# A change to a kernel

A Trainium2 kernel in raw Bass. Each change is traced through the code before it is run; then its result is given, and at the end why.

## The inputs

From the reference program:

~~~python
D_MODEL = 1024
BATCH = 1
SEQ = 512
DEPTH = 1
N_MEM = 256
MIX_WIDTH = D_MODEL
DA_WIDTH = MIX_WIDTH // 2
CV_WIDTH = MIX_WIDTH - DA_WIDTH
DA_HEADS = 4
DA_VDIM = DA_WIDTH // DA_HEADS
DA_QKDIM = DA_VDIM // 2
ROT_DIM = DA_QKDIM // 4
ROPE_THETA = 500000.0
Q_BLOCK = 128
CV_KERNEL = 31
X_HEADS = 4
X_HEAD_DIM = D_MODEL // X_HEADS
D_FF = 2816
FFN_KERNEL = 3
EPS = 1e-6
Q_COLS = DA_HEADS * 2 * DA_QKDIM
K_COLS = DA_HEADS * 2 * DA_QKDIM
V_COLS = DA_HEADS * DA_VDIM
CV_COLS = 2 * CV_WIDTH
IN_COLS = Q_COLS + K_COLS + V_COLS + CV_COLS
SB_HEADS = 8
SB_HEAD_DIM = 128
SB_WIDTH = SB_HEADS * SB_HEAD_DIM
SB_BLOCK = 128
GDN_HEADS = 8
GDN_HEAD_DIM = 128
GDN_WIDTH = GDN_HEADS * GDN_HEAD_DIM
GDN_CONV = 4
GDN_CHUNK = 64
PEER_HEADS = 8
PEER_N_KEYS = 128
PEER_N_EXPERTS = PEER_N_KEYS * PEER_N_KEYS
PEER_D_KEY = 256
PEER_HALF = PEER_D_KEY // 2
PEER_TOPK = 16
PEER_TOKEN_BLOCK = 128
IN_WIDTH = 3 * SB_WIDTH + 3 * GDN_WIDTH + GDN_WIDTH + 2 * GDN_HEADS + 2 * D_MODEL
def setup_inputs(seed=0):
    out = dict(first_inputs(seed))
    for name, value in second_inputs(seed + 1).items():
        if name != "x":
            out[name + "_2"] = value
    return out
def setup_inputs(seed=0):
    import zlib
    import numpy as np
    out = dict(_drawn_inputs(seed))
    spreads = {}
    factors = {'subln_g': 3.09,
     'cv_ln_g': 3.518,
     'cv_ln_b': 3.933,
     'norm_cross_g': 8.0,
     'norm_mem_g': 7.666,
     'norm_ffn_g': 2.794,
     'mix_norm_w_2': 2.962,
     'sb_q_norm_w_2': 25.807,
     'sb_k_norm_w_2': 25.842,
     'gdn_out_norm_w_2': 15.914,
     'ffn_norm_w_2': 26.24}
    for name, (base, spread) in spreads.items():
        noise = np.random.default_rng([zlib.crc32(name.encode()), seed]).standard_normal(out[name].shape)
        drawn = base * np.exp(spread * noise) if base else spread * noise
        out[name] = __import__('jax').numpy.asarray(drawn.astype(out[name].dtype))
    for name, factor in factors.items():
        out[name] = (out[name] * factor).astype(out[name].dtype)
    return out
~~~

## The kernel

This version passes the check below. Parts that the changes do not touch are left out, as marked.

~~~python
import math
from contextlib import ExitStack
import numpy as np
import concourse.bass as bass
from concourse import mybir
P = 128
F32 = mybir.dt.float32
F32R = mybir.dt.float32r
U32 = mybir.dt.uint32
I32 = mybir.dt.int32
ALU = mybir.AluOpType
ACT = mybir.ActivationFunctionType
AX = mybir.AxisListType.X
D = 1024
S = 512
KB = D // P
TB = S // P
NMEM = 256
MB = NMEM // P
EPS = 1e-6
TAPS = 31
# ... lines 22 to 30 stand in the diff
_at = 0
for _name, _n in (("ident", P), ("ones", P), ("swap", P), ("causal", P), ("low", P), ("ups", P), ("upi", P),
                  ("levels", 7 * P), ("iota", P), ("invfreq", 1)):
    CONSTS[_name] = (_at, _n)
    _at += _n
N_CONST = _at
PARAMS = {}
_at = 0
for _name, _n in (("norm_mix", 8), ("norm_cross", 8), ("norm_mem", 8), ("norm_ffn", 8), ("norm_final", 8),
                  ("mix2", 8), ("ffn2", 8), ("subln", 1), ("cv_w", 4 * TAPS), ("cv_b", 4), ("ln_g", 4),
                  ("ln_b", 4), ("ffn_w", 44 * 3), ("sbq", 1), ("sbk", 1), ("gdn_w", 24 * 4), ("gdn_g", 1),
                  ("lam", 4 * 64), ("a_log", 8), ("dt", 8)):
    PARAMS[_name] = (_at, _n)
    _at += _n
N_PARAM = _at
TILE = {}
_at = 0
for _name, _n in (("ckv", 16), ("in_u", 8), ("in_qkv", 12), ("out", 8), ("cq", 8), ("co", 8), ("up", 44),
                  ("down", 22), ("sb_qkv", 24), ("gate_sb", 8), ("branch_sb", 8), ("ba", 1), ("gdn_qkv", 24),
                  ("z", 8), ("gate_gdn", 8), ("branch_gdn", 8), ("out2", 8), ("wq", 16), ("peer", 16 * GROUPS)):
    TILE[_name] = _at
# ... lines 52 to 54 left out
def constants():
# ... lines 56 to 78 left out
    put("iota", r[None, :])
# ... lines 80 to 95 left out
        self.eng, self.sems = eng, sems
        self.n = {}
        self.phase, self.me, self.others = 0, barrier_name, others
    def wait(self, name, k=1):
        self.n[name] = self.n.get(name, 0) + k
        self.eng.wait_ge(self.sems(name), self.n[name])
    def at(self, name, value):
        if value > 0:
            self.eng.wait_ge(self.sems(name), value)
# ... lines 105 to 113 left out
    def meet(self):
        self.arrive()
        for o in self.others:
            self.eng.wait_ge(self.sems(o), self.phase)
def build(nc, a, first=True, second=True):
    with ExitStack() as ctx:
        sem_of = {}
        def sems(name):
            if name not in sem_of:
                sem_of[name] = ctx.enter_context(nc.semaphore(name))
            return sem_of[name]
        def sb(name, shape, dt=F32, on=None):
            return (on or ctx).enter_context(nc.sbuf_tensor("sb_" + name, shape, dt))
        ps = [ctx.enter_context(nc.psum_tensor(f"bank{i}", [P, 512], F32)) for i in range(8)]
# ... lines 128 to 139 left out
        def C(name, i=0, n=None):
            o, w = CONSTS[name]
            return cst[:, o + i:o + i + (n or w)]
# ... lines 143 to 153 left out
        B = {}
# ... lines 155 to 159 left out
                          ("sin", [P, S], F32), ("pos", [P, S], I32), ("p", [P, 2, 2, S], F32),
                          ("att", [P, 2, S], F32), ("attT", [P, 2, S], F32), ("oT", [P, 4, S], F32)]),
            lambda: over([("qx", [P, 8, S], F32), ("px", [P, 2, NMEM], F32), ("pxT", [P, 2, MB, S], F32)]))))
        B.update(over([("zH", [P, FFB, S], F32R), ("zL", [P, FFB, S], F32R), ("uab", [P, 2, 2, S + 2], F32)]))
        B.update(over([("merged", [P, 8, S], F32)], (
            lambda: over([("sbq", [P, 8, S], F32)], (
                lambda: over([("sbk", [P, 8, S], F32), ("sbv", [P, 8, S], F32), ("sbvt", [P, TB, D], F32),
                              ("sbt", [P, 2, 1280], F32), ("Lp", [P, 1280], F32)]),
                lambda: over([("oH", [P, 8, S], F32R), ("oL", [P, 8, S], F32R)]))),
            lambda: over([("gq", [P, 8, S], F32)], (
                lambda: over([("gk", [P, 8, S], F32), ("gv", [P, 8, S], F32)], (
                    lambda: over([("gpad", [P, 4, S + 4], F32)]),
                    lambda: over([(f"gd{i}", [P, 4, P], F32) for i in range(10)] + [
                        ("state", [P, 8, P], F32), ("ga", [P, 10, TB, 8], F32)]))),
# ... lines 174 to 183 stand in the diff
                       ("pzL", [P, 2, 8, S], F32R)]))
        gates, acts = a["gates"], a["acts"]
        block = ctx.enter_context(nc.Block())
        W = a["weights"]
        ident, ones = C("ident"), C("ones")
        def freed(t):
            past = min(max(t - TILE["down"], 0), 22)
            return t // 2 - past // 2
        def tile_ready(E, t):
            E.eng.wait_ge(sems("tile_done"), t + 1)
        def emptied(E, t):
            E.eng.wait_ge(sems(f"bank_free{t % 2}"), freed(t) + 1)
        def empties(ins, t):
            ins.then_inc(sems(f"bank_free{t % 2}"), 1)
        def bank(t, w=S):
            return ps[t % 2][:, 0:w]
        def square(E, x, w=S):
# ... lines 201 to 203 left out
        def norm_act(E, groups, nk, src, nt=TB, split=False, squared=False, when=None, **_):
# ... lines 205 to 218 left out
        def sum_block(E, first, g=0, nt=TB):
# ... lines 220 to 228 left out
        def norm_pe(E, groups, nk, src, nt=TB, summed=False, **_):
# ... lines 230 to 235 left out
        def spread_pe(E, w=S):
# ... lines 237 to 241 left out
        def norm_dve(E, chain, groups, nk, src, gain, scale, nt=TB, split=None, dst=None, each="lo_ready"):
# ... lines 243 to 250 left out
        def root_dve(E, chain, groups, nk, scale, nt=TB):
# ... lines 252 to 254 left out
            v.tensor_scalar(st[:, 0, 0:m], ps[2][:, 0:m], scale, EPS, ALU.mult, ALU.add).then_inc(sems("var_ready"), 1)
            E.wait("std_ready")
            chain(v.reciprocal(st[:, 2, 0:m], st[:, 1, 0:m]))
            chain(v.tensor_tensor(st[:, 3, 0:m], st[:, 2, 0:m], st[:, 2, 0:m], ALU.mult))
            chain(v.tensor_tensor(st[:, 3, 0:m], st[:, 3, 0:m], st[:, 0, 0:m], ALU.mult))
            chain(v.tensor_scalar(st[:, 3, 0:m], st[:, 3, 0:m], -0.5, 1.5, ALU.mult, ALU.add))
            chain(v.tensor_tensor(st[:, 4, 0:m], st[:, 2, 0:m], st[:, 3, 0:m], ALU.mult))
        def diagonal(E, g, nt=TB):
            i = E.made("diag")
            E.at("rb_ready", i - 1)
            nc.vector.tensor_tensor(dg[:, i % 2, 0:nt * P].rearrange("p (a b) -> p a b", b=P),
                                    ident.unsqueeze(1).to_broadcast([P, nt, P]),
                                    st[:, 4, g * nt:(g + 1) * nt].unsqueeze(2).to_broadcast([P, nt, P]),
# ... lines 268 to 310 left out
        def hi_part(E, H, w=S):
# ... lines 312 to 314 left out
        def lo_part(E, what, w=S, name="lo_ready"):
            i, (H, L) = what
            E.wait("hi_ready")
            nc.vector.tensor_tensor(L, tmp[:, i % 4, 0:w], H.bitcast(F32), ALU.subtract).then_inc(sems(name), 1)
        HS = lambda g, k: (hH[:, k, :], hL[:, k, :])
        X = lambda g, k: xT[:, k, :]
# ... lines 321 to 341 left out
            "gdn": beside("gq", lambda g, k: PM("gdn_g"), 1.0 / P),
        }
        v = nc.vector
        act = nc.scalar
        offs = [0, 512, 896, 1152]
        qw = [S - P * kb for kb in range(TB)]
        sb_t = [B["sbt"][:, c, :] for c in range(2)]
        sb_a = [b[:].rearrange("p s t -> p (s t)")[:, 0:1280] for b in (sq, tmp)]
        G = [{}, {}]
        places = [B[f"gd{n}"][:] for n in range(10)] + [b[:, n, :].rearrange("p (x t) -> p x t", x=4)
                                                        for b in (sq, tmp) for n in range(4)]
        for n, name in enumerate(("kw", "vb", "er", "X", "LT", "aT", "T", "R", "N")):
            for c in range(2):
                G[c][name] = places[2 * n + c]
# ... lines 356 to 361 stand in the diff
            E.arrive()
            products("sb_qkv", 8, h_hi, h_lo, ready=parts_ready)
            def tiles_beside_norm(name, at=0, after=None):
                for b in range(8):
                    one_tile(TILE[name] + at + b, h_hi, h_lo, ready=lambda k: norm_beside_pe(E, b, k))
                    if after and b:
                        after(b - 1)
                if after:
                    after(7)
            def turn_values(b):
                emptied(E, TILE["sb_qkv"] + 16 + b)
                E.at("sbv_turned", b - 1)
                for t in range(TB):
                    mm = turn(ps[5 + b % 2][:, t * P:(t + 1) * P], B["sbv"][:, b, t * P:(t + 1) * P])
# ... lines 376 to 386 left out
            def sb_sums(h, kb):
# ... lines 388 to 391 left out
                mm = nc.tensor.matmul(ps[kb][:, 0:qw[kb]], C("low"), B["Lp"][:, offs[kb]:offs[kb] + qw[kb]],
# ... lines 393 to 416 left out
            products("gate_sb", 8, h_hi, h_lo)
            E.wait("sb_o_parts", 8)
            products("branch_sb", 8, lambda k: B["oH"][:, k, :], lambda k: B["oL"][:, k, :])
            E.arrive()
            products("ba", 1, h_hi, h_lo)
            emptied(E, TILE["ba"])
            for t in range(TB):
                mm = turn(ps[5][:, t * P:(t + 1) * P], tmp[:, 0, t * P:(t + 1) * P])
            mm.then_inc(sems("ba_turned"), 1)
            products("gdn_qkv", 8, h_hi, h_lo)
            E.wait("g_ready")
            pe.matmul(ps[6][:, 0:32], C("upi"), B["ga"][:, 1], start=True, stop=True)
# ... lines 429 to 432 left out
            for tb in range(TB):
                ts = slice(tb * P, (tb + 1) * P)
                E.at("gd_end", 2 * tb)
                for c in range(2):
                    g = G[c]
                    E.at("gd_setup", 2 * tb + c)
                    for x in range(4):
                        turn(ps[0][:, col(x)], B["gk"][:, 4 * c + x, ts])
                    for x in range(4):
                        mm = turn(ps[1][:, col(x)], B["gv"][:, 4 * c + x, ts])
# ... lines 443 to 451 left out
                for lv in range(LEVELS):
                    for c in range(2):
                        g = G[c]
                        E.wait("gd_N")
                        if lv == 0 and c == 1:
                            E.at("gd_setup", 2 * tb + 2)
                        if lv:
                            E.wait("gd_T")
                            E.at("gd_R", 14 * tb + 2 * (lv - 1) + c + 1)
# ... lines 461 to 487 left out
                    for x in range(4):
                        pe.matmul(ps[4 + c][:, col(x)], B["state"][:, 4 * c + x], g["er"][:, x], start=True, stop=False)
                        mm = pe.matmul(ps[4 + c][:, col(x)], g["X"][:, x], g["aT"][:, x], start=False, stop=True)
                    mm.then_inc(sems("gd_o"), 1)
                    for x in range(4):
                        mm = pe.matmul(ps[6 + c][:, col(x)], g["kw"][:, x], g["X"][:, x], start=True, stop=True)
                    mm.then_inc(sems("gd_S"), 1)
            E.arrive()
            tiles_beside_norm("z")
            products("gate_gdn", 8, h_hi, h_lo)
            E.eng.wait_ge(sems("gz_done"), 8)
            products("branch_gdn", 8, lambda k: B["goH"][:, k, :], lambda k: B["goL"][:, k, :])
            E.arrive()
# ... lines 501 to 513 stand in the diff
                mm.then_inc(sems("tk_scores"), 1)
            def turn_slots(tb):
# ... lines 516 to 532 stand in the diff
                for r in range(8):
                    i = 8 * j + r
                    E.eng.wait_ge(sems("gb_rows"), i + 1)
                    E.at("gb_copied", i - 3)
                    for x in range(4):
                        mm = pe.matmul(ps[2 + r % 4][:, x * P:(x + 1) * P], B["gated"][:, r % 4, x], B["onehot"][:, r % 4, x],
                                       start=True, stop=True)
                    mm.then_inc(sems("gb_product"), 1)
                    if r % 4 == 3:
                        one_tile(t0 + n, h_hi, h_lo)
                        n += 1
            E.arrive()
            def v_tile(t, z, group):
                one_tile(t, lambda k: B["pzH"][:, z, k, :], lambda k: B["pzL"][:, z, k, :],
                         ready=None if group is None else lambda k: E.at("pz_ready", 8 * group + k + 1))
            t0 += 8 * EARLY
            for g in range(LATE):
                for e in range(8):
                    one_tile(t0 + e, h_hi, h_lo)
# ... lines 552 to 554 left out
            for i in range(EARLY):
# ... lines 556 to 559 left out
        def second_act(E, eng, copy_tiles, squares_behind):
# ... lines 561 to 569 left out
            copy_tiles("sb_qkv", 8, lambda b: B["sbq"][:, b, :])
            for at, name, norm in ((8, "sbk", "sb_q"), (16, "sbv", "sb_k")):
                emptied(E, TILE["sb_qkv"] + at - 2)
                emptied(E, TILE["sb_qkv"] + at - 1)
                for b in range(8):
                    norm_beside_act(E, b, NORMS[norm]["src"])
                    copy_tiles("sb_qkv", 1, lambda _: B[name][:, b, :], at=at + b)
# ... lines 577 to 603 left out
            copy_tiles("gate_sb", 8, lambda b: B["merged"][:, b, :], func=ACT.Sigmoid)
            E.meet()
            copy_tiles("ba", 1, lambda b: tmp[:, 0, :])
# ... lines 607 to 615 left out
            for i in range(25):
# ... lines 617 to 625 left out
                if i < 24:
                    t = TILE["gdn_qkv"] + i
# ... lines 628 to 638 left out
            for tb in range(TB):
                for c in range(2):
                    g = G[c]
                    E.eng.wait_ge(sems("gd_rows"), 2 * (2 * tb + c) + 1)
                    E.at("gd_end", 2 * tb)
# ... lines 644 to 646 left out
                for lv in range(1, LEVELS):
                    for c in range(2):
                        E.eng.wait_ge(sems("gd_X"), 14 * tb + 2 * lv + c + 1)
# ... lines 650 to 654 left out
            for b in range(9):
                if b < 8:
                    norm_beside_act(E, b, NORMS["gdn"]["src"])
                    copy_tiles("z", 1, lambda _: B["gg"][:, b, :], at=b, func=ACT.Silu)
                if b == 3:
                    root_act(E, 8 * TB)
                for g in (2 * b - 10, 2 * b - 9) if b >= 5 else ():
                    E.eng.wait_ge(sems("gz"), g + 1)
                    act.activation(B["goH"][:, g, :], B["gq"][:, g, :], ACT.Copy).then_inc(sems("hi_ready"), 1)
            copy_tiles("gate_gdn", 8, lambda b: B["gg"][:, b, :], func=ACT.Sigmoid)
            for b in range(8):
                E.wait("merged")
                act.activation(hH[:, b, :], B["merged"][:, b, :], ACT.Copy).then_inc(sems("hi_ready"), 1)
            E.meet()
            squares_behind("out2")
# ... lines 670 to 679 stand in the diff
                act.activation(sq[:, slot, :], bank(t), ACT.Gelu).then_inc(sems(f"bank_free{t % 2}"), 1)
                emptied(E, t)
                eng.dma_start(acts[n], sq[:, slot, :]).then_inc(sems(f"spilled{slot}"), 16)
            def keep_slots(tb):
# ... lines 684 to 699 stand in the diff
                stage = B["stage"][:, j % 2]
                for r in range(8):
                    i = 8 * j + r
                    E.eng.wait_ge(sems("gb_product"), i + 1)
                    if r == 0:
                        E.at(f"stage_out{j % 2}", 16 * (j // 2))
                    act.activation(stage[:, :, 4 * r:4 * r + 4].rearrange("p e t -> p t e"),
                                   ps[2 + r % 4][:, :].rearrange("p (t e) -> p t e", t=4), ACT.Copy).then_inc(sems("gb_copied"), 1)
                    if r % 4 == 3:
                        early_gelu(n)
                        n += 1
                E.eng.wait_ge(sems("gb_copied"), 8 * j + 8)
                eng.dma_start(gates[j].rearrange("p e t -> p (e t)"), stage.rearrange("p e t -> p (e t)")).then_inc(
                    sems(f"stage_out{j % 2}"), 16)
            for jj in range(2):
                E.eng.wait_ge(sems(f"stage_out{jj}"), 16 * (TG // 2))
            for b in range(4):
                E.eng.wait_ge(sems(f"spilled{b}"), 16 * 2 * EARLY)
            E.meet()
            t0 += 8 * EARLY
            by_group = gates.rearrange("g p (n e) t -> n p g (e t)", e=8)
            for g in range(LATE):
                E.at("pz_v", 8 * g)
                eng.dma_start(B["Gt"][:].rearrange("p g e t -> p g (e t)"), by_group[g + EARLY]).then_inc(sems("gates_in"), 16)
# ... lines 724 to 742 left out
            for i in range(EARLY):
                for e in range(8):
                    E.eng.wait_ge(sems("pz_v"), 8 * (LATE + i) + e + 1)
                    act.activation(B["pzH"][:, (i + 1) % 2, e, :], tmp[:, e % 4, :], ACT.Copy).then_inc(sems("pz_hi"), 1)
                    if i + 1 < EARLY and e % 4 == 3:
                        load_half(i + 1, e // 4)
            E.meet()
        def second_dve(E, eng, chain, add_tiles):
# ... lines 751 to 765 left out
            for h in range(NH2 + 1):
                if h < NH2:
                    E.wait("sb_t")
                    for kb in reversed(range(TB)):
# ... lines 770 to 773 left out
                        chain(v.scalar_tensor_tensor(out=B["Lp"][:, o], in0=z, scalar=0.0, in1=t_z, op0=ALU.max, op1=ALU.add))
                        v.scalar_tensor_tensor(out=t_z, in0=z, scalar=0.0, in1=t_z, op0=ALU.min, op1=ALU.subtract).then_inc(sems("sb_ls"), 1)
                        v.tensor_tensor(B["Lp"][:, d], B["Lp"][:, d], C("ups"), ALU.mult).then_inc(sems("sb_L"), 1)
                if h >= 1:
                    for kb in reversed(range(TB)):
# ... lines 779 to 781 left out
                        v.tensor_tensor(w_d, w_d, C("ups"), ALU.mult).then_inc(sems("sb_am"), 1)
                if h < NH2:
                    for kb in reversed(range(TB)):
# ... lines 785 to 787 left out
                        v.tensor_tensor(l_a, l_a, ps[kb][:, 0:qw[kb]], ALU.subtract).then_inc(sems("sb_la"), 1)
            E.meet()
            for h in range(NH2):
                E.wait("hi_ready")
                v.tensor_tensor(B["oL"][:, h, :], B["sbq"][:, h, :], B["oH"][:, h, :].bitcast(F32), ALU.subtract).then_inc(sems("sb_o_parts"), 1)
            E.meet()
            for b in range(8):
                t = TILE["branch_sb"] + b
                tile_ready(E, t)
                emptied(E, TILE["gate_sb"] + b)
# ... lines 798 to 804 left out
            v.tensor_tensor(ga(9), bt[:, :, 8:16], PM("dt", 0, 8).unsqueeze(1).to_broadcast([P, TB, 8]), ALU.add).then_inc(sems("ba_raw"), 1)
            E.wait("ga_act", 2)
            E.at("ba_raw", 1)
            chain(v.scalar_tensor_tensor(out=ga(9), in0=ga(9), scalar=0.0, in1=ga(2), op0=ALU.max, op1=ALU.add))
            v.scalar_tensor_tensor(out=ga(1), in0=ga(9), scalar=-1.0, in1=sc[:, 8:16].unsqueeze(1).to_broadcast([P, TB, 8]),
                                   op0=ALU.mult, op1=ALU.mult).then_inc(sems("g_ready"), 1)
            for i in range(24):
                if i == 8:
# ... lines 813 to 816 left out
                    v.tensor_tensor(ga(5), ga(4), ga(2), ALU.subtract).then_inc(sems("gc_ready"), 1)
                if i >= 8:
                    norm_beside_dve(E, chain, i % 8, **NORMS["l2_q" if i < 16 else "l2_k"])
                emptied(E, TILE["gdn_qkv"] + i)
# ... lines 821 to 824 left out
                for k in range(1, 4):
                    ins = v.scalar_tensor_tensor(out=to, in0=u[:, k:S + k], scalar=w(k), in1=to, op0=ALU.mult, op1=ALU.add)
# ... lines 827 to 836 left out
            wide = lambda ap: ap.unsqueeze(1).to_broadcast(bc)
            for tb in range(TB):
                ts = slice(tb * P, (tb + 1) * P)
                gs = lambda m, c: B["ga"][:, m, tb, 4 * c:4 * c + 4].unsqueeze(2).to_broadcast(bc)
                def next_level(c, lv):
                    g = G[c]
                    v.tensor_tensor(g["N"], g["LT"], wide(C("levels", lv * P, P)), ALU.mult).then_inc(sems("gd_N"), 1)
                for c in range(2):
                    g = G[c]
                    h = slice(4 * c, 4 * c + 4)
                    E.at("gd_rows", 2 * (2 * tb + c))
                    v.tensor_tensor(d4(0), wide(C("upi")), gs(1, c), ALU.mult).then_inc(sems("gd_diag"), 1)
                    v.tensor_tensor(d4(1), wide(ident), gs(0, c), ALU.mult).then_inc(sems("gd_diag"), 1)
                    E.wait("gd_er")
                    chain(v.tensor_tensor(g["X"], bank4(4), gs(2, c), ALU.subtract))
# ... lines 852 to 860 left out
                    chain(v.tensor_tensor(g["LT"], g["LT"], wide(C("ups")), ALU.mult))
                    chain(v.tensor_tensor(g["aT"], g["aT"], wide(C("upi")), ALU.mult))
                    E.eng.wait_ge(sems("gd_rows"), 2 * (2 * tb + c) + 2)
# ... lines 864 to 866 left out
                for lv in range(LEVELS):
                    for c in range(2):
                        g = G[c]
                        E.eng.wait_ge(sems("gd_X"), 14 * tb + 2 * lv + c + 1)
                        if lv == 0:
                            v.tensor_tensor(g["T"], wide(ident), bank4(X_BANK[c]), ALU.subtract).then_inc(sems("gd_T"), 1)
                            v.tensor_tensor(g["R"], wide(ident), g["N"], ALU.subtract).then_inc(sems("gd_R"), 1)
                            E.at("gd_R", 14 * tb + c + 1)
                        if lv < LEVELS - 1:
                            next_level(c, lv + 1)
                    for c in range(2 if lv else 0):
                        g = G[c]
                        if lv < LEVELS - 1:
                            E.wait("gd_Y")
                            v.tensor_tensor(g["T"], g["T"], bank4(Y_BANK[c]), ALU.subtract).then_inc(sems("gd_T"), 1)
                        E.wait("gd_YT")
                        v.tensor_tensor(g["R"], g["R"], bank4(X_BANK[c]), ALU.subtract).then_inc(sems("gd_R"), 1)
                for c in range(2):
# ... lines 885 to 887 left out
                    v.tensor_tensor(g["N"], g["N"], g["vb"], ALU.add).then_inc(sems("gd_rhs"), 1)
                for c in range(2):
# ... lines 890 to 895 left out
                    v.tensor_tensor(st8, st8, bank4(6 + c), ALU.add).then_inc(sems("gd_end"), 1)
            E.meet()
            def gated_lo(g):
                E.wait("hi_ready")
                v.tensor_tensor(B["goL"][:, g, :], B["gq"][:, g, :], B["goH"][:, g, :].bitcast(F32), ALU.subtract).then_inc(sems("gz_done"), 1)
            for b in range(8):
                norm_beside_dve(E, chain, b, **NORMS["gdn"])
                for g in (2 * b - 8, 2 * b - 7) if b >= 4 else ():
# ... lines 904 to 907 left out
                    emptied(E, TILE["z"] + g)
# ... lines 909 to 911 left out
            def merged_lo(b):
                E.wait("hi_ready")
                v.tensor_tensor(hL[:, b, :], B["merged"][:, b, :], hH[:, b, :].bitcast(F32), ALU.subtract).then_inc(sems("merged_parts"), 1)
            for b in range(8):
                t = TILE["branch_gdn"] + b
                tile_ready(E, t)
                emptied(E, TILE["gate_gdn"] + b)
                empties(v.tensor_tensor(tmp[:, b % 4, :], bank(t), B["gg"][:, b, :], ALU.mult), t)
                emptied(E, t)
                v.tensor_tensor(B["merged"][:, b, :], B["merged"][:, b, :], tmp[:, b % 4, :], ALU.add).then_inc(sems("merged"), 1)
                if b:
                    merged_lo(b - 1)
            merged_lo(7)
            E.meet()
# ... lines 926 to 939 stand in the diff
                    v.match_replace(wk, vals[:, u8(0)], s, NEG * 1e8).then_inc(sems("tk_read"), 1)
                    E.at("tk_read", 2 * u + c + 1)
                    chain(v.max(vals[:, u8(1)], wk))
                    chain(v.max_index(idx[:, u8(1)], vals[:, u8(1)], wk))
# ... lines 944 to 978 stand in the diff
                    i = 8 * j + r
                    at = lambda c, x: B["slots"][:, c, 4 * i + x:4 * i + x + 1]
                    E.at("gb_product", i - 3)
                    v.tensor_tensor(B["onehot"][:, r % 4], C("iota").unsqueeze(1).to_broadcast(bc),
                                    B["slots"][:, 0, 4 * i:4 * i + 4].unsqueeze(2).to_broadcast(bc), ALU.is_equal)
                    for x in range(4):
                        ins = v.tensor_scalar(B["gated"][:, r % 4, x], C("iota"), at(1, x), at(2, x), ALU.is_equal, ALU.mult)
                    ins.then_inc(sems("gb_rows"), 1)
            E.meet()
            t0 = TILE["peer"] + 8 * EARLY
            by_tg = lambda ap: ap.rearrange("p (g t) -> p g t", g=TG)
            for g in range(LATE):
                E.eng.wait_ge(sems("gates_in"), 16 * g + 16)
                for e in range(9):
                    n = 8 * g + e
                    if e < 8:
                        emptied(E, t0 + e)
# ... lines 996 to 998 left out
                    if e >= 1:
                        E.eng.wait_ge(sems("pz_hi"), n)
                        v.tensor_tensor(B["pzL"][:, 0, e - 1, :], tmp[:, (e - 1) % 4, :], B["pzH"][:, 0, e - 1, :].bitcast(F32),
                                        ALU.subtract).then_inc(sems("pz_ready"), 1)
                for d in range(8):
                    t = t0 + 8 + d
                    tile_ready(E, t)
                    empties(v.tensor_tensor(xT[:, d, :], xT[:, d, :], bank(t), ALU.add), t)
                t0 += 16
            def early_group(i, z):
                for e in range(9):
                    if i is not None and e < 8:
                        t = t0 + 8 * i + e
                        tile_ready(E, t)
                        empties(v.tensor_tensor(xT[:, e, :], xT[:, e, :], bank(t), ALU.add), t)
# ... lines 1014 to 1023 left out
                    if e >= 1:
                        E.eng.wait_ge(sems("pz_hi"), m)
                        v.tensor_tensor(B["pzL"][:, (z + 1) % 2, e - 1, :], tmp[:, (e - 1) % 4, :],
                                        B["pzH"][:, (z + 1) % 2, e - 1, :].bitcast(F32), ALU.subtract).then_inc(sems("pz_ready"), 1)
            for z in range(EARLY + 1):
                early_group(z - 1 if z else None, z if z < EARLY else None)
# ... lines 1030 to 1034 left out
        def _(sp):
# ... lines 1036 to 1045 left out
        def _(pool):
            for t in range(N_TILES):
# ... lines 1048 to 1050 left out
                nc.gpsimd.tensor_scalar(wH[:, t % HIS, :], raw[:, t % RAWS, :], 1.0, 0.0, ALU.mult, ALU.add).then_inc(
# ... lines 1052 to 1055 left out
                nc.gpsimd.tensor_tensor(wL[:, t % LOS, :], raw[:, t % RAWS, :], wH[:, t % HIS, :].bitcast(F32),
                                        ALU.subtract).then_inc(sems("weights_lo"), 1)
        @block.tensor
        def _(pe):
# ... lines 1060 to 1066 left out
            def one_tile(t, H, L, w=S, ready=None):
                pe.wait_ge(sems("weights_lo"), t + 1)
                if t >= 2:
                    pe.wait_ge(sems(f"bank_free{t % 2}"), freed(t))
                for k in range(8):
                    if ready:
                        ready(k)
                    mm = three(bank(t, w), t, H(k), L(k), k, k == 0, k == 7)
                mm.then_inc(sems("tile_done"), 1)
            def parts_ready(k):
# ... lines 1077 to 1080 left out
            def products(name, n, H, L, w=S, at=0, ready=None):
                t0 = TILE[name] + at
                for b in range(n):
                    one_tile(t0 + b, H, L, w, ready=None if b else ready)
            def products_and_sums(name, ready=None):
                for b in range(KB + 2):
                    if b < KB:
                        one_tile(TILE[name] + b, h_hi, h_lo, ready=None if b else ready)
                    if b >= 2:
                        sum_block(E, b == 2)
            def turn(out, in_):
                return nc.tensor.transpose(out, in_, ident)
            h_hi = lambda k: hH[:, k, :]
            h_lo = lambda k: hL[:, k, :]
            pe.wait_ge(sems("consts_in"), 32)
            if first:
                norm_pe(E, **NORMS["mem"])
                m_hi, m_lo = (lambda k: B["mH"][:, k, :]), (lambda k: B["mL"][:, k, :])
                products("ckv", 8, m_hi, m_lo, NMEM, ready=parts_ready)
                for b in range(8):
                    t = TILE["ckv"] + 8 + b
                    one_tile(t, m_hi, m_lo, NMEM)
                    sum_block(E, b == 0)
                    emptied(E, t)
                    E.at("mem_turned", b - 1)
                    for m in range(MB):
                        mm = turn(ps[5 + b % 2][:, m * P:(m + 1) * P], B["vmT"][:, b % 4, m * P:(m + 1) * P])
# ... lines 1108 to 1110 left out
                products("in_u", 8, h_hi, h_lo, ready=parts_ready)
                products("in_qkv", 8, h_hi, h_lo)
                def exchange(b):
                    emptied(E, TILE["in_qkv"] + b)
                    E.at("roped", b - 1)
                    nc.tensor.matmul(ps[3 + b % 2][:, :], C("swap"), B["qkT"][:, b, :], start=True,
                                     stop=True).then_inc(sems("swapped"), 1)
                for b in range(4):
                    one_tile(TILE["in_qkv"] + 8 + b, h_hi, h_lo,
                             ready=lambda k: exchange(2 * b + k // 5) if k in (4, 7) else None)
                for b in range(4):
                    emptied(E, TILE["in_qkv"] + 8 + b)
                    E.at("v_copied", b - 1)
                    for t in range(TB):
                        mm = turn(ps[5 + b % 2][:, t * P:(t + 1) * P], B["vT"][:, b, t * P:(t + 1) * P])
# ... lines 1126 to 1138 left out
                for u in range(len(units) + 1):
                    if u + 2 < len(units):
                        scores(u + 2)
                    if u < len(units):
                        E.wait("att")
                        E.at("attT", u)
                        for kb in range(units[u][1] + 1):
                            mm = turn(ps[6][:, kb * P:(kb + 1) * P], B["att"][:, u % 2, kb * P:(kb + 1) * P])
# ... lines 1147 to 1169 left out
                products_and_sums("out", ready=mixed)
                norm_pe(E, summed=True, **NORMS["cross"])
                E.arrive()
                products("cq", 8, h_hi, h_lo, ready=parts_ready)
                for u in range(17):
                    if u == 0:
                        emptied(E, TILE["cq"] + 6)
                        emptied(E, TILE["cq"] + 7)
# ... lines 1178 to 1184 left out
                    if u >= 1:
# ... lines 1186 to 1189 left out
                        for m in range(MB):
                            mm = turn(ps[4 + w % 2][:, m * P:(m + 1) * P], B["px"][:, w % 2, m * P:(m + 1) * P])
# ... lines 1192 to 1204 left out
                products("up", 44, h_hi, h_lo, ready=parts_ready)
                E.arrive()
                t0 = TILE["down"]
# ... lines 1208 to 1224 left out
            if second:
                second_pe(E, products, products_and_sums, parts_ready, one_tile, turn, h_hi, h_lo)
# ... lines 1227 to 1229 left out
        def _(eng):
            E = side(eng, "act")
            eng.wait_ge(sems("consts_in"), 32)
            def copy_tiles(name, n, to, w=S, at=0, func=ACT.Copy):
                for b in range(n):
                    t = TILE[name] + at + b
                    tile_ready(E, t)
                    empties(act.activation(to(b), bank(t, w), func), t)
            def squares_behind(name):
                for b in range(KB):
                    emptied(E, TILE[name] + b)
                    square(E, xT[:, b, :])
            if first:
# ... lines 1243 to 1246 left out
                copy_tiles("ckv", 8, lambda b: B["kmem"][:, b, :], NMEM)
                eng.wait_ge(sems("x_in"), 16)
                for b in range(8):
# ... lines 1250 to 1252 left out
                    t = TILE["ckv"] + 8 + b
# ... lines 1254 to 1261 left out
                for b in range(4):
                    t = TILE["in_u"] + 2 * b + 1
                    tile_ready(E, t)
                    empties(act.activation(tmp[:, b, :], bank(t), ACT.Sigmoid), t)
                copy_tiles("in_qkv", 8, lambda b: B["qkT"][:, b, :])
                copy_tiles("in_qkv", 4, lambda b: B["vT"][:, b, :], at=8)
# ... lines 1268 to 1308 left out
                copy_tiles("cq", 8, lambda b: B["qx"][:, b, :])
# ... lines 1310 to 1332 left out
                for i in range(FFB + 2):
                    if i < FFB:
                        for c in range(2):
                            t = TILE["up"] + 2 * i + c
# ... lines 1337 to 1350 left out
            if second:
                second_act(E, eng, copy_tiles, squares_behind)
# ... lines 1353 to 1357 left out
        def _(eng):
# ... lines 1359 to 1361 left out
            def add_tiles(name, n=8):
                for b in range(n):
                    t = TILE[name] + b
                    tile_ready(E, t)
                    empties(v.tensor_tensor(xT[:, b, :], xT[:, b, :], bank(t), ALU.add), t)
            if first:
                for n in range(2):
                    chain(v.tensor_tensor(tmp[:, n, 0:64], PM("lam", 128 * n, 64), PM("lam", 128 * n + 64, 64), ALU.mult))
                    v.tensor_reduce(sc[:, n:n + 1], tmp[:, n, 0:64], AX, ALU.add).then_inc(sems("lam_sums"), 1)
                chain(v.tensor_scalar(sc[:, 4:5], PM("subln"), 1.0 - 0.2, None, ALU.mult))
                E.wait("lam_exp")
                chain(v.tensor_scalar(sc[:, 6:7], sc[:, 3:4], sc[:, 2:3], -0.2, ALU.subtract, ALU.add))
# ... lines 1374 to 1385 left out
                chain(v.tensor_scalar(ang, B["attT"][:, 0, :], C("invfreq"), None, ALU.mult))
                magic = 1.5 * 2.0 ** 23
                chain(v.tensor_scalar(y, ang, 1.0 / (2 * math.pi), magic, ALU.mult, ALU.add))
                chain(v.tensor_scalar(y, y, -magic, None, ALU.add))
                c1 = 6.28125
                c2 = float(np.float32(np.floor((2 * math.pi - c1) * 2 ** 21) / 2 ** 21))
                for c in (c1, c2, 2 * math.pi - c1 - c2):
                    chain(v.scalar_tensor_tensor(out=ang, in0=y, scalar=-c, in1=ang, op0=ALU.mult, op1=ALU.add))
# ... lines 1394 to 1396 left out
                chain(v.tensor_scalar(B["cos"][:], B["cos"][:], -2.0, 1.0, ALU.mult, ALU.add))
                chain(v.memset(B["cpad"][:, :, 0:TAPS - 1], 0.0))
                def gate(b):
                    t = TILE["in_u"] + 2 * b
                    tile_ready(E, t)
                    emptied(E, t + 1)
# ... lines 1403 to 1405 left out
                def taps(a, b):
                    for n in range(a, min(b, 4 * TAPS)):
# ... lines 1408 to 1411 left out
                        if k == 0:
                            emptied(E, TILE["in_u"] + 2 * m)
                            ins = v.tensor_scalar(sum_, x, w, PM("cv_b", m), ALU.mult, ALU.add)
                        else:
                            E.at("tap", n - 1)
                            ins = v.scalar_tensor_tensor(out=sum_, in0=x, scalar=w, in1=sum_, op0=ALU.mult, op1=ALU.add)
# ... lines 1418 to 1431 left out
                for b in range(8):
# ... lines 1433 to 1436 left out
                    v.tensor_tensor(q, q, tmp[:, b % 2, :], ALU.add).then_inc(sems("roped"), 1)
                taps(BEFORE, BEHIND)
                E.meet()
                def maxima(u):
                    i = units[u][1]
                    for c in range(2):
                        b = ps[2 * (u % 3) + c]
                        E.wait("scores")
                        chain(v.tensor_tensor(b[:, i * P:(i + 1) * P], b[:, i * P:(i + 1) * P], C("causal"), ALU.add))
                        chain(v.tensor_reduce(ss[:, u % 2, c:c + 1], b[:, 0:P * (i + 1)], AX, ALU.max))
                        v.tensor_scalar(ss[:, u % 2, 2 + c:3 + c], ss[:, u % 2, c:c + 1], -0.125, None, ALU.mult).then_inc(sems("row_max"), 1)
                maxima(0)
                for u, (h, i) in enumerate(units):
# ... lines 1450 to 1455 left out
                    chain(v.reciprocal(ss[:, o, 6:8], ss[:, o, 4:6]))
# ... lines 1457 to 1459 left out
                    v.scalar_tensor_tensor(out=B["att"][:, o, 0:w], in0=B["p"][:, o, 1, 0:w], scalar=ss[:, o, 8:9],
                                                    in1=B["att"][:, o, 0:w], op0=ALU.mult, op1=ALU.add).then_inc(sems("att"), 1)
                E.meet()
                E.wait("mean")
                for k in range(4):
                    v.scalar_tensor_tensor(out=B["cacc"][:, k, :], in0=ps[5][:, :], scalar=-1.0 / 512,
                                                    in1=B["cacc"][:, k, :], op0=ALU.mult, op1=ALU.add).then_inc(sems("centred"), 1)
# ... lines 1467 to 1470 left out
                for k in range(4):
                    E.wait("hi_ready")
                    v.tensor_tensor(hL[:, 4 + k, :], B["cacc"][:, k, :], hH[:, 4 + k, :].bitcast(F32), ALU.subtract).then_inc(sems("conv_parts"), 1)
# ... lines 1474 to 1477 left out
                for u in range(17):
                    if u < 16:
                        E.wait("scores")
                        chain(v.tensor_reduce(ss[:, u % 2, 0:1], ps[(2, 3, 0)[u % 3]][:, 0:NMEM], AX, ALU.max))
                        v.tensor_scalar(ss[:, u % 2, 2:3], ss[:, u % 2, 0:1], -1.0 / 16, None, ALU.mult).then_inc(sems("row_max"), 1)
                    if u >= 1:
                        o = (u - 1) % 2
                        E.wait("probs")
                        chain(v.reciprocal(ss[:, o, 6:7], ss[:, o, 4:5]))
                        v.tensor_scalar(B["px"][:, o, :], B["px"][:, o, :], ss[:, o, 6:7], None, ALU.mult).then_inc(sems("att"), 1)
                        if u % TB == 0:
                            h = (u - 1) // TB
                            for b in range(2):
                                E.wait("xo_hi")
                                v.tensor_tensor(hL[:, 2 * h + b, :], ps[6 + b][:, :], hH[:, 2 * h + b, :].bitcast(F32),
                                                         ALU.subtract).then_inc(sems("xo_taken"), 1)
# ... lines 1494 to 1499 left out
                for i in range(FFB + 2):
                    if i < FFB:
                        E.at("v_ready", E.n["made v"])
                        for c in range(2):
                            t = TILE["up"] + 2 * i + c
                            emptied(E, t)
# ... lines 1506 to 1509 left out
                            for k in (1, 0):
                                ins = v.scalar_tensor_tensor(out=to, in0=u[:, k:S + k], scalar=PM("ffn_w", wcol + k), in1=to,
                                                             op0=ALU.mult, op1=ALU.add)
# ... lines 1513 to 1525 left out
                for d in range(8):
                    if d % 4 == 3:
                        tile_ready(E, TILE["down"] + (22 * (d + 1)) // 8 - 1)
                    else:
                        E.wait("down")
                    v.tensor_tensor(xT[:, d, :], xT[:, d, :], ps[3 + d % 2][:, :], ALU.add).then_inc(sems("down_taken"), 1)
# ... lines 1532 to 1562 left out
def second_weights(i):
# ... lines 1564 to 1567 left out
    peer = [u[:EARLY].reshape(-1, P, D), np.concatenate([u, d], 1)[EARLY:].reshape(-1, P, D), d[:EARLY].reshape(-1, P, D)]
# ... lines 1569 to 1582 left out
def kernel(**inputs):
# ... lines 1584 to 1591 left out
    a["acts"] = nc.dram_tensor("acts", (8 * EARLY, P, S), F32, kind="Internal").ap()
# ... lines 1593 to 1595 left out
~~~

## The check

Each version is built for the chip and then run in the instruction-level simulator with its race detector on. The run must end, and the outputs must be finite and agree with the reference within bounds. A version can fail by a data race, a semaphore race, a deadlock, NaN or inf, wrong values, a read of memory that it has not written, or a refusal by the build. The simulator fills memory that was never written with NaN and refuses most reads of bytes that still belong to an earlier tile.

## Change 1, to the kernel above

~~~diff
--- before.py
+++ after.py
@@ -22,9 +22,10 @@
 FFB = 2816 // P
 NH2 = 8
 GROUPS = 16
-EARLY = 12
-BESIDE = (1, 1, 1, 2, 2, 2, 2, 5)
+EARLY = 10
 LATE = GROUPS - EARLY
+def tiles_beside(u):
+    return 10 if u % 16 == 15 else (1, 2, 1, 1, 2)[u % 16 % 5]
 TG = S // 32
 NEG = -1e30
 CONSTS = {}
@@ -174,10 +175,10 @@
                 lambda: over([("goH", [P, 8, S], F32R), ("goL", [P, 8, S], F32R), ("gg", [P, 8, S], F32)]))))))
         B.update(over([("slots", [P, 3, S], F32)], (
             lambda: over([("qp", [P, 16, S], F32), ("keys", [P, 16, P], F32), ("work", [P, 256], F32),
-                          ("cand", [P, 256], F32), ("v12", [P, 2, 16], F32), ("i12", [P, 8, 2, 16], U32),
-                          ("cv", [P, 8, 16], F32), ("ci", [P, 8, 16], U32), ("cc", [P, 2, 8, 16], U32),
-                          ("cf", [P, 2, 8, 16], F32), ("if12", [P, 8, 2, 16], F32), ("eq", [P, 2048], F32),
-                          ("eg", [P, 4, P], F32)]),
+                          ("cand", [P, 256], F32), ("v12", [P, 2, 16], F32), ("i12", [P, 2, 8, 2, 16], U32),
+                          ("cv", [P, 2, 8, 16], F32), ("ci", [P, 2, 8, 16], U32), ("cc", [P, 2, 2, 8, 16], U32),
+                          ("cf", [P, 2, 2, 8, 16], F32), ("if12", [P, 2, 8, 2, 16], F32), ("eq", [P, 2048], F32),
+                          ("eg", [P, 2, 4, P], F32)]),
             lambda: over([("onehot", [P, 4, 4, P], F32), ("gated", [P, 4, 4, P], F32),
                           ("stage", [P, 2, P, 32], F32)]))))
         B.update(over([("Gt", [P, TG, 8, 32], F32), ("Ga", [P, 8, S], F32), ("pzH", [P, 2, 8, S], F32R),
@@ -356,6 +357,8 @@
         LEVELS = 7
         X_BANK, Y_BANK = (6, 4), (7, 5)
         col = lambda x: slice(x * P, (x + 1) * P)
+        def unit(u):
+            return u // 16 * 2 + u % 2, u % 16 // 2
         def second_pe(E, products, products_and_sums, parts_ready, one_tile, turn, h_hi, h_lo):
             pe = E.eng
             norm_pe(E, **NORMS["mix2"])
@@ -501,13 +504,14 @@
             products_and_sums("out2", ready=lambda k: E.wait("merged_parts"))
             norm_pe(E, summed=True, **NORMS["ffn2"])
             E.arrive()
-            products("wq", 16, h_hi, h_lo, ready=parts_ready)
-            E.meet()
+            for b in range(2):
+                one_tile(TILE["wq"] + b, h_hi, h_lo, ready=None if b else parts_ready)
             t0 = TILE["peer"]
             pe.wait_ge(sems("keys_in"), 16)
             def key_scores(u):
-                tb, h = u // 8, u % 8
+                tb, h = unit(u)
                 E.at("tk_read", 2 * (u - 1))
+                emptied(E, TILE["wq"] + 2 * h + 1)
                 for c in range(2):
                     mm = pe.matmul(ps[2 + u % 2][:, c * P:(c + 1) * P], B["qp"][:, 2 * h + c, tb * P:(tb + 1) * P],
                                    B["keys"][:, 2 * h + c, :], start=True, stop=True)
@@ -516,17 +520,19 @@
                 E.at("slots_copied", 3 * tb)
                 for c in range(3):
                     E.wait("tk_expert")
-                    turn(ps[4 + c][:, 0:P], B["eg"][:, c]).then_inc(sems("slots_turned"), 1)
-            n = 0
+                    turn(ps[4 + c][:, 0:P], B["eg"][:, tb % 2, c]).then_inc(sems("slots_turned"), 1)
+            n = -14
             key_scores(0)
             for u in range(32):
                 if u + 1 < 32:
                     key_scores(u + 1)
-                for _ in range(BESIDE[u % 8]):
+                for _ in range(tiles_beside(u)):
                     one_tile(t0 + n, h_hi, h_lo)
                     n += 1
-                if u % 8 == 0 and u:
-                    turn_slots(u // 8 - 1)
+                if u == 15:
+                    turn_slots(0)
+                    turn_slots(1)
+            turn_slots(2)
             turn_slots(3)
             E.meet()
             for j in range(TG):
@@ -670,10 +676,12 @@
             norm_act(E, squared=True, **NORMS["ffn2"])
             eng.dma_start(B["keys"][:], a["keys"].rearrange("n d k -> d n k")).then_inc(sems("keys_in"), 16)
             E.meet()
-            copy_tiles("wq", 16, lambda b: B["qp"][:, b, :])
-            E.meet()
+            copy_tiles("wq", 2, lambda b: B["qp"][:, b, :])
             t0 = TILE["peer"]
             def early_gelu(n):
+                if n < 0:
+                    copy_tiles("wq", 1, lambda _: B["qp"][:, 16 + n, :], at=16 + n)
+                    return
                 t, slot = t0 + n, n % 4
                 tile_ready(E, t)
                 E.at(f"spilled{slot}", 16 * (n // 4))
@@ -684,16 +692,18 @@
                 for c in range(3):
                     E.wait("slots_turned")
                     act.activation(B["slots"][:, c, tb * P:(tb + 1) * P], ps[4 + c][:, 0:P], ACT.Copy).then_inc(sems("slots_copied"), 1)
-            n = 0
+            n = -14
             for u in range(32):
-                for b in range(BESIDE[u % 8]):
-                    if b == 3:
+                for b in range(tiles_beside(u)):
+                    if b == 2:
                         E.wait("tk_centred")
                         act.activation(B["cv"][:], B["cv"][:], ACT.Exp).then_inc(sems("tk_exp"), 1)
                     early_gelu(n)
                     n += 1
-                if u % 8 == 0 and u:
-                    keep_slots(u // 8 - 1)
+                if u == 15:
+                    keep_slots(0)
+                    keep_slots(1)
+            keep_slots(2)
             keep_slots(3)
             E.meet()
             for j in range(TG):
@@ -926,14 +936,13 @@
             add_tiles("out2")
             norm_dve(E, chain, **NORMS["ffn2"])
             E.meet()
-            E.meet()
             u8 = lambda o: slice(8 * o, 8 * o + 8)
             for u in range(32):
-                tb, h = u // 8, u % 8
+                tb, h = unit(u)
                 E.wait("tk_scores")
                 for c in range(2):
                     s = ps[2 + u % 2][:, c * P:(c + 1) * P]
-                    vals, idx = B["v12"][:, c], B["i12"][:, h, c]
+                    vals, idx = B["v12"][:, c], B["i12"][:, tb % 2, h, c]
                     wk = B["work"][:, c * P:(c + 1) * P]
                     chain(v.max(vals[:, u8(0)], s))
                     chain(v.max_index(idx[:, u8(0)], vals[:, u8(0)], s))
@@ -944,35 +953,39 @@
                 cand = B["cand"][:].rearrange("p (i j) -> p i j", i=16)
                 chain(v.tensor_tensor(cand, B["v12"][:, 0].unsqueeze(2).to_broadcast([P, 16, 16]),
                                       B["v12"][:, 1].unsqueeze(1).to_broadcast([P, 16, 16]), ALU.add))
-                cv, ci = B["cv"][:, h], B["ci"][:, h]
+                cv, ci = B["cv"][:, tb % 2, h], B["ci"][:, tb % 2, h]
                 chain(v.max(cv[:, u8(0)], B["cand"][:]))
                 chain(v.max_index(ci[:, u8(0)], cv[:, u8(0)], B["cand"][:]))
                 chain(v.match_replace(B["work"][:], cv[:, u8(0)], B["cand"][:], NEG * 1e8))
                 chain(v.max(cv[:, u8(1)], B["work"][:]))
                 chain(v.max_index(ci[:, u8(1)], cv[:, u8(1)], B["work"][:]))
-                if h < 7:
+                if u % 16 < 15:
                     continue
+                top = B["eg"][:, :, 3, 0:8]
+                chain(v.tensor_copy(top, B["cv"][:, :, :, 0]))
+                v.tensor_tensor(B["cv"][:], B["cv"][:], top.unsqueeze(3).to_broadcast([P, 2, 8, 16]),
+                                ALU.subtract).then_inc(sems("tk_centred"), 1)
                 chain(v.tensor_single_scalar(B["cc"][:, 0], B["ci"][:], 4, ALU.logical_shift_right))
                 chain(v.tensor_single_scalar(B["cc"][:, 1], B["ci"][:], 15, ALU.bitwise_and))
                 chain(v.tensor_copy(B["cf"][:], B["cc"][:]))
                 chain(v.tensor_copy(B["if12"][:], B["i12"][:]))
                 eq = B["eq"][:].rearrange("p (n i) -> p n i", i=16)
-                E.at("slots_turned", 3 * tb)
-                for c in range(2):
-                    E.at("tk_expert", 3 * tb + c)
-                    chain(v.tensor_tensor(eq, B["cf"][:, c].rearrange("p h s -> p (h s)").unsqueeze(2).to_broadcast([P, P, 16]),
-                                          C("iota", 0, 16).unsqueeze(1).to_broadcast([P, P, 16]), ALU.is_equal))
-                    e4 = B["eq"][:].rearrange("p (h s i) -> p h s i", h=8, i=16)
-                    chain(v.tensor_tensor(e4, e4, B["if12"][:, :, c].unsqueeze(2).to_broadcast([P, 8, 16, 16]), ALU.mult))
-                    v.tensor_reduce(B["eg"][:, c], eq, AX, ALU.add).then_inc(sems("tk_expert"), 1)
-                cvs = B["cv"][:]
-                chain(v.tensor_copy(B["eg"][:, 3, 0:8], B["cv"][:, :, 0]))
-                v.tensor_tensor(cvs, cvs, B["eg"][:, 3, 0:8].unsqueeze(2).to_broadcast([P, 8, 16]), ALU.subtract).then_inc(sems("tk_centred"), 1)
-                E.wait("tk_exp")
-                chain(v.tensor_reduce(B["eg"][:, 3, 8:16], cvs, AX, ALU.add))
-                chain(v.reciprocal(B["eg"][:, 3, 16:24], B["eg"][:, 3, 8:16]))
-                v.tensor_tensor(B["eg"][:, 2].rearrange("p (h s) -> p h s", h=8), cvs,
-                                         B["eg"][:, 3, 16:24].unsqueeze(2).to_broadcast([P, 8, 16]), ALU.mult).then_inc(sems("tk_expert"), 1)
+                e4 = B["eq"][:].rearrange("p (h s i) -> p h s i", h=8, i=16)
+                for z in range(2):
+                    tb = u // 16 * 2 + z
+                    E.at("slots_turned", 3 * tb - 3)
+                    for c in range(2):
+                        E.at("tk_expert", 3 * tb + c)
+                        chain(v.tensor_tensor(eq, B["cf"][:, c, z].rearrange("p h s -> p (h s)").unsqueeze(2).to_broadcast([P, P, 16]),
+                                              C("iota", 0, 16).unsqueeze(1).to_broadcast([P, P, 16]), ALU.is_equal))
+                        chain(v.tensor_tensor(e4, e4, B["if12"][:, z, :, c].unsqueeze(2).to_broadcast([P, 8, 16, 16]), ALU.mult))
+                        v.tensor_reduce(B["eg"][:, z, c], eq, AX, ALU.add).then_inc(sems("tk_expert"), 1)
+                    if z == 0:
+                        E.wait("tk_exp")
+                        chain(v.tensor_reduce(B["eg"][:, :, 3, 8:16], B["cv"][:], AX, ALU.add))
+                        chain(v.reciprocal(B["eg"][:, :, 3, 16:24], B["eg"][:, :, 3, 8:16]))
+                    v.tensor_tensor(B["eg"][:, z, 2].rearrange("p (h s) -> p h s", h=8), B["cv"][:, z],
+                                    B["eg"][:, z, 3, 16:24].unsqueeze(2).to_broadcast([P, 8, 16]), ALU.mult).then_inc(sems("tk_expert"), 1)
             E.meet()
             for j in range(TG):
                 for r in range(8):
~~~

### Trace

1. The diff, hunk by hunk.
- Constants: `EARLY` goes from 12 to 10, and `BESIDE` becomes `tiles_beside(u)`.
- Buffers: `i12`, `cv`, `ci`, `cc`, `cf`, `if12` and `eg` get a second half.
- `unit(u)` maps u to (tb, h).
- PE: only 2 `wq` tiles stand in front, a `meet` goes, `key_scores` uses `unit` and adds an `emptied` wait, n starts at -14, and `turn_slots` moves.
- ACT: 2 copies stand in front, a `meet` goes, `early_gelu` copies `wq` when n < 0, the exp moves to b == 2, and `keep_slots` moves.
- DVE: one `meet` goes, the indices gain `tb % 2`, and the final work runs once per 16 units over both halves.

2. Tile counts. For u%16 from 0 to 14, the pattern (1,2,1,1,2) runs three times and gives 21; u%16 = 15 adds 10. That is 31 per half and 62 in all. From n = -14 the end is n = 48. The gates loop adds two tiles for each of TG = 16 groups, 32, reaching 80 = 8 * `EARLY`. The totals agree on PE and ACT.

3. Space. The growth is 1024 (`i12`) + 512 (`cv`) + 512 (`ci`) + 1024 (`cc`) + 1024 (`cf`) + 1024 (`if12`) + 2048 (`eg`) = 7168 bytes per partition. That alternative becomes 32768 (`qp`) + 8192 (`keys`) + 1024 + 1024 + 128 + 2048 + 1024 + 1024 + 2048 + 2048 + 2048 + 8192 + 4096 = 65664 bytes, and `slots` adds 6144. The next overlay, `Gt`, `Ga`, `pzH` and `pzL`, takes 16384 + 16384 + 32768 + 32768 = 98304 bytes, which is larger. The growth stays under it.

4. Barriers. Each of PE, ACT and DVE loses one meeting after `wq`, so the phases still match. That meeting ordered ACT's writes of `qp` before PE's reads. Does something replace it? `key_scores` now holds `emptied(E, TILE["wq"] + 2 * h + 1)`, which waits for the second of the two blocks it reads. The first is copied earlier on the same ACT queue, which the Trainium skill's PSUM page calls strict FIFO. The data order therefore hangs on this wait, and its progress needs its own count.

5. Tile indices. The sizes give `down` = 104, `sb_qkv` = 126, `gate_sb` = 150, `branch_sb` = 158, `ba` = 166, `gdn_qkv` = 167, `z` = 191, `gate_gdn` = 199, `branch_gdn` = 207, `out2` = 215, `wq` = 223 and `peer` = 239. Hence `t0 + n` at n = -14 is 225, which is `wq` + 2, directly after the two front tiles 223 and 224. The numbering is continuous.

6. First trips on PE. `key_scores(0)`: unit(0) = (0, 0), waiting for tile 224. Tiles 223 and 224 have been issued, and ACT copies both with `copy_tiles("wq", 2, ...)`. It passes.
In iteration u = 0, `key_scores(1)`: unit(1) = (1, 0), the same tile 224, passes. Then `tiles_beside(0)` = 1, so tile 225 is issued and n becomes -13.
In iteration u = 1, `key_scores(2)` comes before that iteration's tiles. unit(2) = (0, 1), so h = 1 and the wait is for tile 223 + 3 = 226.

7. Has tile 226 been issued by then? Issued so far: 223, 224, 225. Tile 226 is the first `one_tile` of `tiles_beside(1)`, which stands after `key_scores(2)` in PE's stream. The wait is `wait_ge(bank_free0, freed(226) + 1)`. `past` is 22, so freed(226) = 113 - 11 = 102 and the wait needs 103.

8. Could `bank_free0` already hold 103? Tile 224 is the last even tile issued; its emptying brings the count to freed(224) + 1 = 112 - 11 + 1 = 102. The odd tile 225 increments `bank_free1`. `freed` subtracts the 22 down tiles as 11 per parity, and `one_tile` uses the same count to protect the bank, so no spare increment appears in the printed lines. The 103rd can only be the emptying of 226.

9. Can ACT supply it? After `early_gelu(-14)` copies tile 225, ACT reaches u = 1 and `early_gelu(-13)`, whose `copy_tiles` begins with `tile_ready(E, 226)`: `tile_done` >= 227. Only PE's matmuls for 226 give that increment, and PE stands in front of them. DVE handles units 0 and 1, then stops at `E.wait("tk_scores")` for the third. It does increment `tk_read`, but PE's `E.at("tk_read", 2)` is already satisfied by unit 0. Pool's weight tiles do not touch `bank_free0`. PE and ACT wait on each other for ever.

10. Is this the only short place? `key_scores(4)`, called at u = 3, needs 6 tiles: issued are 2 + 1 + 2 + 1 = 6, enough. `key_scores(6)` at u = 5 needs 8: 2 + 7 = 9. `key_scores(14)` at u = 13 needs 16: 2 + 7 + 7 + 1 + 2 = 19 issued in total, enough. Only `key_scores(2)` is one tile short.

11. Top-k tail. `eg` half z is reused at tb = 2, behind `slots_turned` >= 3, and at tb = 3, behind 6; these are the three turns of tb = 0 and of tb = 1. `eq` reuse waits on `tk_expert` 3*tb + c, which counts every earlier reduce. `tk_centred` rises before the `tk_exp` wait, and ACT's exp at b == 2 of unit 15 needs only that. No fault shows here.

12. Slot copies. `turn_slots(0)` and `turn_slots(1)` follow u = 15 on PE, `keep_slots(0)` and `keep_slots(1)` do so on ACT, and `E.at("slots_copied", 3 * tb)` orders banks 4 to 6 between turns. This would hold if reached.

13. Weighing. The data paths of the doubled buffers hold in the lines traced. The new wait in `key_scores(2)` asks for tile 226 before PE has issued it, a cycle independent of timing and met at the second unit. The forecast is a hang in the PE/ACT pair, before any top-k result is used.

Verdict before the run: it deadlocks (chance of passing: 3 in 100).

### Result

The version deadlocked.

~~~text
DeadlockException: Deadlock detected!
simulate(): machine quiescent with 38 timeline(s) still parked — deadlock:
  core 0 I-12518: parked on SemWait { wait: SyncWait { sync_type: semaphore, id: 115, ant_name: Some("bank_free0"), wait_mode: sem_ge_imm, wait_value: Some(103), wait_reg: None }, receive_overhead_ns: 29 }
  core 0 I-22194: parked on SemWait { wait: SyncWait { sync_type: semaphore, id: 108, ant_name: Some("tile_done"), wait_mode: sem_ge_imm, wait_value: Some(227), wait_reg: None }, receive_overhead_ns: 8 }
[cut]
~~~

## Trying a fix

Steps 7 to 9 hold: `bank_free0` at 103 is PE's wait for tile 226 in `key_scores(2)`, and `tile_done` at 227 is ACT's wait for the same tile. Two tiles must stand beside unit 0; reordering `tiles_beside` supplies this and keeps each sum of seven.

~~~diff
--- before.py
+++ after.py
@@ -26,5 +26,5 @@
 LATE = GROUPS - EARLY
 def tiles_beside(u):
-    return 10 if u % 16 == 15 else (1, 2, 1, 1, 2)[u % 16 % 5]
+    return 10 if u % 16 == 15 else (2, 1, 1, 1, 2)[u % 16 % 5]
 TG = S // 32
 NEG = -1e30
~~~

Before `key_scores` of units 2, 4, 6, 8, 10, 12 and 14, PE has issued 4, 6, 9, 12, 14, 18 and 20 tiles against needs of 4, 6, 8, 10, 12, 14 and 16. PE and ACT share the function, and the total stays 62. No buffer grows. The remaining risk is a fault hidden behind the hang, in the doubled top-k buffers or in left-out lines that use `EARLY`. Chance of passing: 88 in 100.

The patched version passed the check.

The run confirms that tile 226 now precedes its wait and that nothing hidden behind the hang fails in the simulator; the patched version was not run on a chip. The patch cures the fault, adds no wait and keeps the change whole. It moves one tile from the second unit of each group of five to the first. "Two tiles must stand beside unit 0" is too strong: a third `wq` tile in front would also serve, with the start of `n` and the tile counts adjusted to match.

## Why change 1 failed

The rule comes from the code: an in-order stream cannot wait for an increment that depends on an instruction standing after that wait in the same stream. Before the change, all sixteen `wq` products and their copies stood before a meeting of the engines, and every key score came after it, so no consumer could precede its tile.

A chip would hang too, since neither semaphore can reach its value there. No chip was run.

The trace in hindsight. The forecast of a hang was right. Steps 6 to 9 decided it.

Step 10 has one false count: "2 + 7 + 7 + 1 + 2 = 19 issued in total". Before `key_scores(14)` the iterations 0 to 12 give 7 + 7 + 1 + 2 + 1 = 18, so 20 tiles are issued with the two in front. The need is 16, so its conclusion stands.

The patched version keeps the doubled buffers and moved slot turns of steps 3, 11 and 12, and its pass meets no fault there in the simulator.

To carry over. When a barrier is replaced by per-tile waits and the remaining tiles are interleaved with their consumers, count for each consumer call how many tiles the same engine has issued before that call, leaving out those of the current iteration when the call comes first.
